# S5 output stage: full-height state matmuls over a zero-padded weight tile, with the S5 and Winograd pools re-budgeted

A Trainium2 kernel in Tile, reviewed for correctness before it was run.

## The reference

~~~python
import jax, jax.numpy as jnp
from jax import lax
import numpy as np
D_MODEL = 1024
BATCH = 1
SEQ = 1024
DEPTH = 1
CHUNK = 64
EPS = 1e-6
D_FF = 2816
S5_WIDTH = D_MODEL
S5_GROUP = 16
S5_GROUPS = S5_WIDTH // S5_GROUP
S5_STATE = 64
D_INNER = 2 * D_MODEL
SSD_HEADDIM = 64
SSD_HEADS = D_INNER // SSD_HEADDIM
SSD_GROUPS = 8
SSD_HPG = SSD_HEADS // SSD_GROUPS
SSD_STATE = 128
CONV_K = 4
CONV_DIM = D_INNER + 2 * SSD_GROUPS * SSD_STATE
N_BRANCH = 2
IN_SPLITS = (S5_WIDTH, D_INNER, CONV_DIM, SSD_HEADS, N_BRANCH * D_MODEL)
D_IN = S5_WIDTH + D_INNER + CONV_DIM + SSD_HEADS + N_BRANCH * D_MODEL
kernel_name = "hybrid_s5_ssd_gated_macaron"
def rmsnorm(x, g):
    xf = x.astype(jnp.float32)
    y = xf * lax.rsqrt(jnp.mean(xf * xf, axis=-1, keepdims=True) + EPS)
    return (y * g.astype(jnp.float32)).astype(x.dtype)
def swiglu(h, w_gate, w_up, w_down):
    return (jax.nn.silu(h @ w_gate) * (h @ w_up)) @ w_down
def s5_branch(u, A_re, A_im, log_dt, B_re, B_im, C_re, C_im, d_skip, w_glu, b_glu):
    f32 = jnp.float32
    bsz, L, _ = u.shape
    uf = u.astype(f32).reshape(bsz, L, S5_GROUPS, S5_GROUP)
    dt = jnp.exp(log_dt.astype(f32))[:, None]
    lr, li = A_re.astype(f32), A_im.astype(f32)
    mag = jnp.exp(lr * dt)
    ar, ai = mag * jnp.cos(li * dt), mag * jnp.sin(li * dt)
    den = lr * lr + li * li
    cr = ((ar - 1.0) * lr + ai * li) / den
    ci = (ai * lr - (ar - 1.0) * li) / den
    Br, Bi = B_re.astype(f32), B_im.astype(f32)
    bbr = cr[..., None] * Br - ci[..., None] * Bi
    bbi = cr[..., None] * Bi + ci[..., None] * Br
    bu_r = jnp.einsum('blgm,gnm->blgn', uf, bbr)
    bu_i = jnp.einsum('blgm,gnm->blgn', uf, bbi)
    a_r = jnp.broadcast_to(ar, bu_r.shape)
    a_i = jnp.broadcast_to(ai, bu_i.shape)
    def combine(e1, e2):
        a1r, a1i, b1r, b1i = e1
        a2r, a2i, b2r, b2i = e2
        return (a2r * a1r - a2i * a1i,
                a2r * a1i + a2i * a1r,
                a2r * b1r - a2i * b1i + b2r,
                a2r * b1i + a2i * b1r + b2i)
    _, _, s_r, s_i = lax.associative_scan(combine, (a_r, a_i, bu_r, bu_i), axis=1)
    y = (jnp.einsum('blgn,gmn->blgm', s_r, C_re.astype(f32))
         - jnp.einsum('blgn,gmn->blgm', s_i, C_im.astype(f32)))
    y = y.reshape(bsz, L, S5_WIDTH) + d_skip.astype(f32) * u.astype(f32)
    g = jax.nn.gelu(y)
    out = g * jax.nn.sigmoid(g @ w_glu.astype(f32) + b_glu.astype(f32))
    return out.astype(u.dtype)
def causal_depthwise_conv(x, w, b):
    y = lax.conv_general_dilated(
        x, w[:, None, :].astype(x.dtype), window_strides=(1,),
        padding=[(CONV_K - 1, 0)], dimension_numbers=('NWC', 'WIO', 'NWC'),
        feature_group_count=CONV_DIM)
    return y + b.astype(x.dtype)
def ssd_branch(z, xbc, dt_raw, conv_w, conv_b, A_log, dt_bias, d_head, norm_w):
    f32 = jnp.float32
    bsz, L, _ = z.shape
    nc = L // CHUNK
    xbc = jax.nn.silu(causal_depthwise_conv(xbc, conv_w, conv_b))
    xs, Bm, Cm = jnp.split(xbc, [D_INNER, D_INNER + SSD_GROUPS * SSD_STATE], axis=-1)
    x = xs.reshape(bsz, nc, CHUNK, SSD_GROUPS, SSD_HPG, SSD_HEADDIM).astype(f32)
    Bm = Bm.reshape(bsz, nc, CHUNK, SSD_GROUPS, SSD_STATE).astype(f32)
    Cm = Cm.reshape(bsz, nc, CHUNK, SSD_GROUPS, SSD_STATE).astype(f32)
    dt = jax.nn.softplus(dt_raw.astype(f32) + dt_bias.astype(f32))
    dt = dt.reshape(bsz, nc, CHUNK, SSD_GROUPS, SSD_HPG)
    A = -jnp.exp(A_log.astype(f32)).reshape(SSD_GROUPS, SSD_HPG)
    a_cum = jnp.cumsum(dt * A, axis=2)
    seg = a_cum[:, :, :, None] - a_cum[:, :, None]
    mask = jnp.tril(jnp.ones((CHUNK, CHUNK), dtype=bool))[:, :, None, None]
    Lmat = jnp.exp(jnp.where(mask, seg, -jnp.inf))
    cb = jnp.einsum('bcign,bcjgn->bcijg', Cm, Bm)
    w = cb[..., None] * Lmat * dt[:, :, None]
    y_diag = jnp.einsum('bcijgk,bcjgkp->bcigkp', w, x)
    decay_to_end = jnp.exp(a_cum[:, :, -1:] - a_cum)
    xw = x * (decay_to_end * dt)[..., None]
    states = jnp.einsum('bclgn,bclgkp->bcgkpn', Bm, xw)
    chunk_decay = jnp.exp(a_cum[:, :, -1])
    def step(h, inp):
        dec, s = inp
        return dec[..., None, None] * h + s, h
    h0 = jnp.zeros((bsz, SSD_GROUPS, SSD_HPG, SSD_HEADDIM, SSD_STATE), f32)
    _, prev = lax.scan(step, h0, (jnp.moveaxis(chunk_decay, 1, 0), jnp.moveaxis(states, 1, 0)))
    prev = jnp.moveaxis(prev, 0, 1)
    y_off = jnp.einsum('bcign,bcgkpn->bcigkp', Cm, prev) * jnp.exp(a_cum)[..., None]
    y = y_diag + y_off + d_head.astype(f32).reshape(SSD_GROUPS, SSD_HPG)[:, :, None] * x
    y = y.reshape(bsz, L, D_INNER).astype(z.dtype)
    return rmsnorm(y * jax.nn.silu(z), norm_w)
def setup_inputs(seed: int = 0) -> dict:
    key = jax.random.key(seed)
    ks = iter(jax.random.split(key, 40))
    f32 = jnp.float32
    def nrm(shape, scale):
        return jax.random.normal(next(ks), shape, f32) * scale
    def gain(shape):
        return 1.0 + nrm(shape, 0.02)
    Dp = DEPTH
    x = jax.random.normal(next(ks), (BATCH, SEQ, D_MODEL), f32)
    inp = {"x": x}
    inp["ffn1_norm"] = gain((Dp, D_MODEL))
    inp["ffn1_w_gate"] = nrm((Dp, D_MODEL, D_FF), D_MODEL ** -0.5)
    inp["ffn1_w_up"] = nrm((Dp, D_MODEL, D_FF), D_MODEL ** -0.5)
    inp["ffn1_w_down"] = nrm((Dp, D_FF, D_MODEL), D_FF ** -0.5)
    inp["mix_norm"] = gain((Dp, D_MODEL))
    inp["w_in"] = nrm((Dp, D_MODEL, D_IN), D_MODEL ** -0.5)
    inp["conv_w"] = nrm((Dp, CONV_K, CONV_DIM), CONV_K ** -0.5)
    inp["conv_b"] = nrm((Dp, CONV_DIM), 0.02)
    inp["s5_A_re"] = -0.5 + nrm((Dp, S5_GROUPS, S5_STATE), 0.01)
    inp["s5_A_im"] = jnp.pi * jnp.arange(S5_STATE, dtype=f32) + nrm((Dp, S5_GROUPS, S5_STATE), 0.01)
    inp["s5_log_dt"] = jax.random.uniform(next(ks), (Dp, S5_GROUPS), f32,
                                          np.log(0.001), np.log(0.1))
    inp["s5_B_re"] = nrm((Dp, S5_GROUPS, S5_STATE, S5_GROUP), (2 * S5_GROUP) ** -0.5)
    inp["s5_B_im"] = nrm((Dp, S5_GROUPS, S5_STATE, S5_GROUP), (2 * S5_GROUP) ** -0.5)
    inp["s5_C_re"] = nrm((Dp, S5_GROUPS, S5_GROUP, S5_STATE), S5_STATE ** -0.5)
    inp["s5_C_im"] = nrm((Dp, S5_GROUPS, S5_GROUP, S5_STATE), S5_STATE ** -0.5)
    inp["s5_D"] = nrm((Dp, S5_WIDTH), 1.0)
    inp["s5_w_glu"] = nrm((Dp, S5_WIDTH, S5_WIDTH), S5_WIDTH ** -0.5)
    inp["s5_b_glu"] = nrm((Dp, S5_WIDTH), 0.02)
    inp["ssd_A_log"] = jnp.log(jax.random.uniform(next(ks), (Dp, SSD_HEADS), f32, 1.0, 16.0))
    dt0 = jnp.exp(jax.random.uniform(next(ks), (Dp, SSD_HEADS), f32, np.log(0.001), np.log(0.1)))
    inp["ssd_dt_bias"] = dt0 + jnp.log(-jnp.expm1(-dt0))
    inp["ssd_D"] = gain((Dp, SSD_HEADS))
    inp["ssd_norm"] = gain((Dp, D_INNER))
    inp["w_proj_s5"] = nrm((Dp, S5_WIDTH, D_MODEL), S5_WIDTH ** -0.5)
    inp["w_proj_ssd"] = nrm((Dp, D_INNER, D_MODEL), D_INNER ** -0.5)
    inp["b_gate"] = nrm((Dp, N_BRANCH * D_MODEL), 0.02)
    inp["w_out"] = nrm((Dp, D_MODEL, D_MODEL), D_MODEL ** -0.5)
    inp["ffn2_norm"] = gain((Dp, D_MODEL))
    inp["ffn2_w_gate"] = nrm((Dp, D_MODEL, D_FF), D_MODEL ** -0.5)
    inp["ffn2_w_up"] = nrm((Dp, D_MODEL, D_FF), D_MODEL ** -0.5)
    inp["ffn2_w_down"] = nrm((Dp, D_FF, D_MODEL), D_FF ** -0.5)
    inp["final_norm"] = gain((D_MODEL,))
    return inp
def reference(x, ffn1_norm, ffn1_w_gate, ffn1_w_up, ffn1_w_down, mix_norm, w_in,
              conv_w, conv_b, s5_A_re, s5_A_im, s5_log_dt, s5_B_re, s5_B_im,
              s5_C_re, s5_C_im, s5_D, s5_w_glu, s5_b_glu, ssd_A_log, ssd_dt_bias,
              ssd_D, ssd_norm, w_proj_s5, w_proj_ssd, b_gate, w_out,
              ffn2_norm, ffn2_w_gate, ffn2_w_up, ffn2_w_down, final_norm):
    split_at = [sum(IN_SPLITS[:i + 1]) for i in range(len(IN_SPLITS) - 1)]
    for i in range(DEPTH):
        x = x + 0.5 * swiglu(rmsnorm(x, ffn1_norm[i]), ffn1_w_gate[i], ffn1_w_up[i], ffn1_w_down[i])
        h = rmsnorm(x, mix_norm[i])
        proj = h @ w_in[i]
        u_s5, z, xbc, dt_raw, gate_logits = jnp.split(proj, split_at, axis=-1)
        y_s5 = s5_branch(u_s5, s5_A_re[i], s5_A_im[i], s5_log_dt[i], s5_B_re[i], s5_B_im[i],
                         s5_C_re[i], s5_C_im[i], s5_D[i], s5_w_glu[i], s5_b_glu[i])
        y_ssd = ssd_branch(z, xbc, dt_raw, conv_w[i], conv_b[i], ssd_A_log[i], ssd_dt_bias[i],
                           ssd_D[i], ssd_norm[i])
        gates = jax.nn.sigmoid(gate_logits + b_gate[i])
        g_s5, g_ssd = jnp.split(gates, 2, axis=-1)
        merged = g_s5 * (y_s5 @ w_proj_s5[i]) + g_ssd * (y_ssd @ w_proj_ssd[i])
        x = x + merged @ w_out[i]
        x = x + 0.5 * swiglu(rmsnorm(x, ffn2_norm[i]), ffn2_w_gate[i], ffn2_w_up[i], ffn2_w_down[i])
    return rmsnorm(x, final_norm)
_drawn_inputs = setup_inputs
def setup_inputs(seed=0):
    import zlib
    import numpy as np
    out = dict(_drawn_inputs(seed))
    spreads = {}
    factors = {'ffn1_norm': 5.45,
     'mix_norm': 3.554,
     'conv_b': 19.461,
     's5_A_re': 64.0,
     's5_A_im': 32.192,
     's5_log_dt': 32.544,
     's5_B_re': 45.496,
     's5_B_im': 45.48,
     's5_C_re': 44.8,
     's5_C_im': 45.032,
     's5_b_glu': 200.0,
     'ssd_D': 200.0,
     'ssd_norm': 36.941,
     'b_gate': 27.779,
     'ffn2_norm': 26.46,
     'final_norm': 24.4}
    for name, (base, spread) in spreads.items():
        noise = np.random.default_rng([zlib.crc32(name.encode()), seed]).standard_normal(out[name].shape)
        drawn = base * np.exp(spread * noise) if base else spread * noise
        out[name] = __import__('jax').numpy.asarray(drawn.astype(out[name].dtype))
    for name, factor in factors.items():
        out[name] = (out[name] * factor).astype(out[name].dtype)
    return out
~~~

## The kernel before

This version failed with a data race:

~~~text
PsumBankConflict: PSUM bank conflict (core 0): PE WRITE(py_1645_7760) and the earlier PE WRITE(py_1645_7760) both use PSUM bank 6, partitions 0-31, and nothing orders them: the earlier instruction is PE instruction #3639 and engine PE is only synchronized with PE instructions through #3622. PSUM collision: two Tensor Engine matmuls from different row tiles (stationary operands at SBUF partitions 0 and 64, tiling mode 64x128) write the same PSUM bank quadrant (partitions 0-127 and 0-127) without ordering. The PE array runs different row tiles of one tiling mode concurrently; on trn2 this is NRT error 1004 (PSUM_COLLISION) at 4 or more fp32 columns per matmul and silently wrong sums at 1-2 columns. Order the two with a semaphore wait, or put them on different banks. (neuron-cc's scheduler fences such pairs, in a pass concourse does not run; Tile serializes the accesses to each PSUM bank.)
Prior Instruction I-7763 :  PE Matmult wait:S[Pool_49]>=308 out=[dt.float32@py_1645_7760_set:[[512, 128], [1, 128]]] in=[dt.float32@wo_1620_7679_set+512:[[1024, 64], [1, 128]], dt.float32@sp_1639_7747_set:[[512, 64], [1, 128]]] start_tensor_calc=False stop_tensor_calc=True tile_size=(64, 128) tile_position=(0, 0) 
[cut]
~~~

Parts that the change does not touch are left out, as marked.

~~~python
from contextlib import ExitStack
import concourse.bass as bass
import concourse.tile as tile
from concourse import mybir
F32 = mybir.dt.float32
F32R = mybir.dt.float32r
I32 = mybir.dt.int32
AF = mybir.ActivationFunctionType
ALU = mybir.AluOpType
PSUM = bass.MemoryType.PSUM
DRAM = bass.MemoryType.DRAM
D = 1024
L = 1024
KT = 8
NH = 2
TW = 512
DFF = 2816
NF = DFF // 128
EPS = 1e-6
NG = 8
UPLAIN = 4
S5T = 5
NPL1, NPL2 = 6, 1
NCH = 8
NCONST, NCP = 528, 272
# ... lines 26 to 32 left out
MAGIC = 12582912.0
# ... lines 34 to 39 left out
class Block:
    def __init__(self, tc, I, ctx):
        self.tc, self.nc, self.I, self.ctx = tc, tc.nc, I, ctx
        nc = self.nc
        pool = lambda name, bufs, **kw: ctx.enter_context(tc.tile_pool(name=name, bufs=bufs, reuse_waits="tile", **kw))
# ... lines 45 to 51 left out
        self.consts = cp.tile([128, NCP], F32, name="consts")
# ... lines 53 to 56 left out
        self.ones = cp.tile([128, 128], F32, name="ones")
        nc.gpsimd.memset(self.ones, 1.0)
        self.gains = cp.tile([128, 4 * KT], F32, name="gains")
        nc.scalar.dma_start(out=self.gains, in_=I["gains"])
        self.bgate = cp.tile([128, 16], F32, name="bgate")
        nc.scalar.dma_start(out=self.bgate, in_=I["bgate"])
        self.bglu = cp.tile([128, 8], F32, name="bglu")
# ... lines 64 to 66 left out
        self.magic = cp.tile([128, 8], I32, name="magic")
# ... lines 68 to 71 left out
    def pool(self, name, bufs, **kw):
        return self.tc.tile_pool(name=name, bufs=bufs, reuse_waits="tile", **kw)
    def unit(self, src):
        nc = self.nc
        raw = self.wp.tile([128, 1024], F32, name=self.nm("wraw"), tag="raw", bufs=2)
        nc.sync.dma_start(out=raw, in_=src)
        res = []
        for i in range(2):
            r = raw[:, i * TW:(i + 1) * TW]
            hi = self.wp.tile([128, TW], F32R, name=self.nm("whi"), tag="whi", bufs=3)
            nc.scalar.copy(hi, r)
            lo = self.wp.tile([128, TW], F32R, name=self.nm("wlo"), tag="wlo", bufs=3)
# ... lines 84 to 91 left out
    def split(self, src, pool, tag, bufs=None):
        nc = self.nc
        kw = dict(bufs=bufs) if bufs else {}
        hi = pool.tile([128, TW], F32R, name=self.nm(tag + "h"), tag=tag + "h", **kw)
        nc.scalar.copy(hi, src)
        lo = pool.tile([128, TW], F32R, name=self.nm(tag + "l"), tag=tag + "l", **kw)
        nc.vector.tensor_tensor(out=lo, in0=src, in1=hi.bitcast(F32), op=ALU.subtract)
        return hi, lo
    def rstd_bcast(self, sums, n, rbs=None):
        nc, p = self.nc, self.np_
        w = 4 * len(sums)
        pst = self.psB.tile([128, w], F32, name=self.nm("pst"), tag="b")
# ... lines 104 to 108 left out
        col = lambda nme, dt=F32: p.tile([128, 8], dt, name=self.nm(nme), tag=nme, bufs=2)[:, 0:w]
# ... lines 110 to 122 left out
        for i in range(len(sums)):
            dg = p.tile([128, TW], F32, name=self.nm("dg"), tag="ndg", bufs=2)
            self.tt(dg.rearrange("p (t i) -> p t i", t=4), bc(self.ident, 4, 1), bc(y[:, 4 * i:4 * i + 4], 128, 2),
                    ALU.mult)
            psr = self.psB.tile([128, TW], F32, name=self.nm("psr"), tag="b")
            nc.tensor.matmul(psr, lhsT=self.ones, rhs=dg, start=True, stop=True)
            rb = rbs[i] if rbs else p.tile([128, TW], F32, name=self.nm("rb"), tag="nrb", bufs=2)
# ... lines 130 to 132 left out
    def sumsq(self, sums, x, k):
        nc = self.nc
        if k in (0, KT - 1):
            sums.append(self.np_.tile([128, TW], F32, name=self.nm("ss"), tag="nss" if k == 0 else "nsl", bufs=2))
            nc.scalar.activation(sums[-1], x, AF.Square)
        else:
            sq = self.np_.tile([128, TW], F32, name=self.nm("sq"), tag="nsq", bufs=2)
            nc.scalar.activation(sq, x, AF.Square)
            self.tt(sums[0], sums[0], sq, ALU.add, nc.gpsimd)
    def norm(self, x, gidx, rp, by_half=False):
# ... lines 143 to 145 left out
        rb = [rp.tile([128, TW], F32, name=self.nm("rbm"), tag="rbm", bufs=2) for _ in range(NH)]
        def one(k, hf):
            gc = self.gains[:, gidx * KT + k:gidx * KT + k + 1]
            hi = self.hp.tile([128, TW], F32R, name=self.nm("hh"), tag="hh", bufs=16)
            nc.scalar.activation(hi, x[k][hf], AF.Copy, scale=gc)
            lo = self.hp.tile([128, TW], F32R, name=self.nm("hl"), tag="hl", bufs=16)
# ... lines 152 to 165 left out
    def lin(self, u, h, by_half=False):
        res = [self.psA.tile([128, TW], F32, name=self.nm("ps"), tag="a") for _ in range(NH)]
# ... lines 168 to 175 left out
    def down(self, src, act, by_half=False):
        for hfs in ([(0,), (1,)] if by_half else [(0, 1)]):
            for i in range(2):
                for j, (hi, lo) in enumerate(self.unit(src[i])):
                    for m in range(4 * i + 2 * j, 4 * i + 2 * j + 2):
                        for hf in hfs:
                            ps = self.psA.tile([128, TW], F32, name=self.nm("pd"), tag="a")
# ... lines 183 to 186 left out
    def wino_prep(self, h, rb, tp, pool, keep=None):
        G, A, S, M = self.nc.gpsimd, ALU.add, ALU.subtract, ALU.mult
        self.ops = {"B11": h[0][:4], "B21": h[0][4:], "B22": h[1][4:], "T4": h[1][:4], "T1": [], "T2": [], "T3": []}
        ops = self.ops
        p2 = [tp.tile([128, TW], F32, name=self.nm("p2"), tag="p2", bufs=2) for _ in range(NH)]
# ... lines 192 to 194 left out
        for k in range(4):
            q = []
            for i, hf in ((0, 1), (0, 0), (1, 1), (1, 0)):
                hi, lo = h[hf][k + 4 * i]
                t = tp.tile([128, TW], F32, name=self.nm("tb"), tag=f"tb{i}{hf}", bufs=1 if (i, hf) != (1, 0) else 4)
# ... lines 200 to 228 left out
    def wsplit(self, src):
        hi = self.wp.tile([128, TW], F32R, name=self.nm("whi"), tag="whi", bufs=3)
        self.nc.scalar.copy(hi, src)
        lo = self.wp.tile([128, TW], F32R, name=self.nm("wlo"), tag="wlo", bufs=3)
        self.tt(lo, src, hi.bitcast(F32), ALU.subtract)
        return hi, lo
    def wino(self, src, ops, fp, cbufs=8):
        nc, G = self.nc, self.nc.gpsimd
        A, S = ALU.add, ALU.subtract
        raw = []
        for i in range(2):
            r = self.wp.tile([128, 1024], F32, name=self.nm("wraw"), tag="raw", bufs=2)
# ... lines 241 to 243 left out
        s1, s2, s3 = (fp.tile([128, TW], F32, name=self.nm("ws"), tag="ws", bufs=3) for _ in range(3))
# ... lines 245 to 247 left out
        tmp = lambda: fp.tile([128, TW], F32, name=self.nm("ct"), tag="ct", bufs=cbufs)
        def prod(w, b):
            ps = self.psA.tile([128, TW], F32, name=self.nm("pw"), tag="a")
# ... lines 251 to 283 left out
    def ffn_chunk(self, c, x, h, rb, pre, fp, tp, step, w0=None):
        nc = self.nc
        M = ALU.mult
        src = [self.I[pre + s][2 * c:2 * c + 2] for s in ("gate", "up")]
        act = [[None] * 2 for _ in range(NH)]
        for ft in range(2):
            sil = []
            for hf, pg in enumerate(self.lin(w0 if w0 and ft == 0 else self.unit(src[0][ft]), h, w0 and ft == 0)):
                s = tp.tile([128, TW], F32, name=self.nm("sil"), tag="sil", bufs=2)
# ... lines 293 to 299 left out
        self.ffn_down(c, x, pre, act, step=step)
    def ffn_down(self, c, x, pre, act, final=False, step=None):
        for m, hf, ps in self.down(self.I[pre + "down"][2 * c:2 * c + 2], act, final):
            self.stt(x[m][hf], ps, 0.5, x[m][hf], ALU.mult, ALU.add)
            if step and m % 2 and hf:
                step()
    def ffn_wino(self, chunks, x, rb, pre, fp, tp):
        nc = self.nc
        M = ALU.mult
# ... lines 309 to 324 left out
    def ffn(self, x, h, rb, pre, nplain, after, side=None, w0=None):
        NC = NF // 2
# ... lines 327 to 350 left out
    def exp(self, tmp, out, x):
        M, A, S = ALU.mult, ALU.add, ALU.subtract
# ... lines 353 to 370 left out
    def mix_consts(self, cp):
        nc, I = self.nc, self.I
        self.convw = cp.tile([128, 160], F32, name="convw")
        nc.sync.dma_start(out=self.convw, in_=I["convw"])
        self.ssdn = cp.tile([128, 16], F32, name="ssdn")
        nc.sync.dma_start(out=self.ssdn, in_=I["ssdn"])
        self.dhead = cp.tile([128, 16], F32, name="dhead")
        nc.sync.dma_start(out=self.dhead, in_=I["dhead"])
        nc.vector.tensor_scalar(out=self.dhead, in0=self.dhead, scalar1=0.5, scalar2=None, op0=ALU.mult)
        cm = cp.tile([128, 5, 256], F32, name="cm")
        nc.sync.dma_start(out=cm, in_=self.cmD)
        self.dth, self.acum, self.ea, self.dec, self.de = (cm[:, i] for i in range(5))
    def ssd_dt_in(self, h, rb, tp):
        nc, I = self.nc, self.I
        size = lambda nme: 512 if nme in ("dtT", "et", "ek", "eq", "eb") else 288 if nme == "spe" else 256
        self.tmp = lambda nme, n=512, dt=F32: tp.tile([128, size(nme)], dt, name=self.nm(nme), tag=nme,
                                                      bufs=2 if nme == "dtT" else 1)[:, 0:n]
        wd = self.wp.tile([128, 2 * TW], F32, name="wdt", tag="raw", bufs=2)[:, 0:256]
        nc.sync.dma_start(out=wd, in_=I["wdt"])
        whi = self.wp.tile([128, TW], F32R, name="wdth", tag="whi", bufs=3)[:, 0:256]
        nc.scalar.copy(whi, wd)
        wlo = self.wp.tile([128, TW], F32R, name="wdtl", tag="wlo", bufs=3)[:, 0:256]
        self.tt(wlo, wd, whi.bitcast(F32), ALU.subtract)
        dtT = []
        for hf in range(NH):
            ps = self.psA.tile([128, TW], F32, name=self.nm("psdt"), tag="a")
# ... lines 397 to 402 left out
    def ssd_dt(self, dtT, cp):
        nc, I = self.nc, self.I
        M, A, S = ALU.mult, ALU.add, ALU.subtract
# ... lines 406 to 412 left out
        pt = self.psB.tile([128, TW], F32, name=self.nm("pt"), tag="b")
# ... lines 414 to 438 left out
        self.dth = cp.tile([128, n], F32, name="dth")
        self.ts(self.dth, v, 0.5, M)
        self.tt(r3(v), r3(v), bc(aneg, NCH, 1), M)
        pc = self.psB.tile([128, TW], F32, name=self.nm("pc"), tag="b")
        nc.tensor.matmul(pc[:, 0:n], lhsT=self.tri, rhs=v, start=True, stop=True)
        nc.tensor.matmul(pc[:, n:2 * n], lhsT=self.ones, rhs=v, start=True, stop=True)
        pd = self.psB.tile([128, TW], F32, name=self.nm("pcd"), tag="b")
        nc.tensor.matmul(pd[:, 0:n], lhsT=suf, rhs=v, start=True, stop=True)
        nc.tensor.matmul(pd[:, n:2 * n], lhsT=tric, rhs=v, start=True, stop=True)
        self.acum = cp.tile([128, n], F32, name="acum")
        nc.scalar.copy(self.acum, pd[:, n:2 * n])
        pa = self.psB.tile([128, TW], F32, name=self.nm("pa"), tag="b")
# ... lines 451 to 454 left out
        self.acD = self.dr.tile([NCH * NG, 512], F32, name="acD")
# ... lines 456 to 458 left out
        dec3 = cp.tile([128, 3 * n], F32, name="dec3")
# ... lines 460 to 465 left out
        self.cmD = self.dr.tile([128, 5, n], F32, name="cmD")
# ... lines 467 to 469 left out
    def ssd_in(self, g, h, sp):
        nc = self.nc
        M, A = ALU.mult, ALU.add
        out = {}
        for key, u, t in (("x0", XS0 + 2 * g, 2 * g), ("x1", XS0 + 2 * g + 1, 2 * g + 1), ("B", B0 + g, 16 + g),
# ... lines 475 to 479 left out
            for hf, ps in enumerate(self.lin(w, h)):
                xp = sp.tile([128, TW + 3], F32, name=self.nm("xp"), tag="xp", bufs=2)
# ... lines 482 to 487 left out
                v = sp.tile([128, TW], F32, name=self.nm("xbc"), tag="xbc" + key, bufs=4 if key[0] == "x" else 3)
# ... lines 489 to 491 left out
                th = sp.tile([128, TW], F32, name=self.nm("th"), tag="th", bufs=2)
# ... lines 493 to 497 left out
    def ssd_scan(self, g, xb, sp):
        nc, pe = self.nc, self.nc.tensor
        M, A, S = ALU.mult, ALU.add, ALU.subtract
        st = None
        for c in range(NCH):
# ... lines 503 to 507 left out
            e = self.spB.tile([128, 512], F32, name=self.nm("e"), tag="e", bufs=3)
# ... lines 509 to 512 left out
            T = self.psB.tile([128, TW], F32, name=self.nm("T"), tag="b")
            pe.matmul(T[:, 384:512], lhsT=Bt[:, sl], rhs=Ct[:, sl], start=True, stop=True)
            pe.transpose(T[:, 0:128], x0[:, sl], self.ident)
            pe.transpose(T[:, 128:256], x1[:, sl], self.ident)
            pe.transpose(T[:, 256:384], Bt[:, sl], self.ident)
            cb = sp.tile([128, 128], F32, name=self.nm("cb"), tag="cb", bufs=2)
            self.stt(cb, T[:, 384:512], 0.25, self.tri, M, M)
            xdt = sp.tile([128, 256], F32, name=self.nm("xdt"), tag="xdt", bufs=2)
            self.tt(h4(xdt), h4(T[:, 0:256]), bc(self.dth[:, col], 64, 2), M)
            self.tt(h4(e), h4(e), bc(cb, 4, 1), M)
            Y = self.psB.tile([128, TW], F32, name=self.nm("Y"), tag="b")
            for hh in range(4):
                q = slice(hh * 64, (hh + 1) * 64)
                pe.matmul(Y[:, q], lhsT=e[:, hh * 128:(hh + 1) * 128], rhs=xdt[:, q], start=True, stop=True)
            if c:
                pe.matmul(Y[:, 256:512], lhsT=Ct[:, sl], rhs=st, start=True, stop=True)
            Z = self.psB.tile([128, TW], F32, name=self.nm("Z"), tag="b")
            if c < NCH - 1:
                bt = sp.tile([128, 128], F32, name=self.nm("bt"), tag="bt", bufs=2)
                nc.scalar.activation(bt, T[:, 256:384], AF.Copy, scale=0.5)
                xw = sp.tile([128, 256], F32, name=self.nm("xw"), tag="xw", bufs=2)
                self.tt(h4(xw), h4(xdt), bc(self.de[:, col], 64, 2), M, eng=nc.gpsimd)
                pe.matmul(Z[:, 0:256], lhsT=bt, rhs=xw, start=True, stop=True)
                new = sp.tile([128, 256], F32, name=self.nm("st"), tag="st", bufs=2)
                if c == 0:
                    nc.scalar.copy(new, Z[:, 0:256])
                else:
                    self.tt(h4(new), h4(st), bc(self.dec[:, col], 64, 2), M, eng=nc.gpsimd)
                    self.tt(new, Z[:, 0:256], new, A)
            y = sp.tile([128, 256], F32, name=self.nm("y"), tag="y", bufs=2)
# ... lines 543 to 547 left out
            for i, xt in enumerate((x0, x1)):
                pe.transpose(Z[:, 256 + i * 128:384 + i * 128], y[:, i * 128:(i + 1) * 128], self.ident)
                self.stt(xt[:, sl], xt[:, sl], self.dhead[:, 2 * g + i:2 * g + i + 1],
                         Z[:, 256 + i * 128:384 + i * 128], M, A)
            if c < NCH - 1:
                st = new
    def ssd_z(self, g):
        out = [[None] * 2 for _ in range(NH)]
        for hf in range(NH):
            for i in range(2):
                z = self.spB.tile([128, TW], F32, name=self.nm("z"), tag="z", bufs=4)
                self.nc.sync.dma_start(out=z, in_=self.zD[2 * g + i, hf])
                out[hf][i] = z
        return out
    def ssd_y(self, g, z, xb, sp):
        nc = self.nc
        M, A, S = ALU.mult, ALU.add, ALU.subtract
        out = [[None] * 2 for _ in range(NH)]
        for hf in range(NH):
            for i in range(2):
# ... lines 568 to 571 left out
                sq = sp.tile([128, TW], F32, name=self.nm("sq"), tag="th", bufs=2)
                nc.scalar.activation(sq, zz, AF.Square)
                self.tt(self.sss[hf], self.sss[hf], sq, A, eng=nc.gpsimd)
                hi = self.spB.tile([128, TW], F32R, name=self.nm("yh"), tag="yh", bufs=4)
                nc.scalar.activation(hi, zz, AF.Copy, scale=gcol)
                lo = self.spB.tile([128, TW], F32R, name=self.nm("yl"), tag="yl", bufs=4)
# ... lines 578 to 580 left out
    def ssd_proj(self, g, y, acc, ap):
        nc = self.nc
        for m, hf, ps in self.down(self.I["w_pssd"][2 * g:2 * g + 2], y):
            if g == 0:
                acc[m][hf] = ap.tile([128, TW], F32, name=self.nm("acc"), tag="acc")
# ... lines 586 to 588 left out
    def ssd(self, h, acc, sp, ap, cp):
        nc = self.nc
        self.sss = []
        for hf in range(NH):
            s = ap.tile([128, TW], F32, name=f"sss{hf}", bufs=1)
            nc.gpsimd.memset(s, 0.0)
            self.sss.append(s)
        xb = self.ssd_in(0, h, sp)
        for g in range(NG):
            z = self.ssd_z(g)
            nxt = self.ssd_in(g + 1, h, sp) if g + 1 < NG else None
            with self.tc.high_priority(2000):
                self.ssd_scan(g, xb, sp)
            y = self.ssd_y(g, z, xb, sp)
            self.ssd_proj(g, y, acc, ap)
            xb = nxt
    def cmul(self, p, outr, outi, ar, ai, br, bi, shape, eng=None, tag="cm", neg=False):
        M, A, S = ALU.mult, ALU.add, ALU.subtract
# ... lines 607 to 610 left out
        def tmp():
            t = p.tile([128, n], F32, name=self.nm(tag), tag=tag, bufs=3)
# ... lines 613 to 628 left out
    def s5_params(self, p, p2):
        nc, I, pe = self.nc, self.I, self.nc.tensor
        M, A, S = ALU.mult, ALU.add, ALU.subtract
        G = nc.gpsimd
        col = lambda nme: p.tile([128, 32], F32, name=nme)
        par = p.tile([128, 96], F32, name="s5par")
        nc.scalar.dma_start(out=par, in_=I["s5par"])
        lr, li, ldt = par[:, 0:32], par[:, 32:64], par[:, 64:96]
        dt, mag, th, k, r = col("s5dt"), col("s5mag"), col("s5th"), col("s5k"), col("s5r")
        tmp = lambda nme, n, dt=F32: p.tile([128, 32], dt, name=self.nm(nme), tag=nme, bufs=1)
        self.exp(tmp, dt, ldt)
        self.tt(mag, lr, dt, M)
        self.exp(tmp, mag, mag)
        self.tt(th, li, dt, M)
        self.ts(k, th, INV2PI, M, MAGIC, A)
        self.ts(k, k, MAGIC, S)
        self.stt(r, k, -PI2A, th, M, A)
        self.stt(r, k, -PI2B, r, M, A)
        self.stt(r, k, -PI2C, r, M, A)
# ... lines 648 to 663 left out
        pwr, pwi = (p.tile([128, 32, 9], F32, name=n) for n in ("pwr", "pwi"))
        pdr, pdi = (p.tile([128, 32, 8], F32, name=n) for n in ("pdr", "pdi"))
# ... lines 666 to 692 left out
        rr, ri = (p.tile([128, 10, 32], F32, name=n) for n in ("s5rr", "s5ri"))
# ... lines 694 to 708 left out
        self.m8D = self.dr.tile([128, 32], F32, name="m8D")
        nc.scalar.dma_start(out=self.m8D, in_=mag)
        dsk = p.tile([128, 8], F32, name="s5dsk")
        nc.scalar.dma_start(out=dsk, in_=I["s5D"])
        bbds = [[p.tile([128, 4, 2, 16], F32, name=f"bbd{j}{i}") for i in range(2)] for j in range(2)]
        kpad = p.tile([128, 256], F32, name="kpad")
        for b in bbds[0] + bbds[1] + [kpad]:
            G.memset(b, 0.0)
        self.winD = self.dr.tile([8, 128, 2, 512], F32, name="winD")
        self.woD = self.dr.tile([8, 128, 2, 4, 128], F32, name="woD")
        self.kD = self.dr.tile([8, 128, 256], F32, name="kD")
        self.eD = self.dr.tile([8, 128, 2, 512], F32, name="eD")
        def build(ft):
            pr = slice(4 * ft, 4 * ft + 4)
            BC = p2.tile([128, 4, 4, 16], F32, name=self.nm("BC"), tag="BC", bufs=1)
            nc.gpsimd.dma_start(out=BC, in_=I["s5BC"][ft])
            yield
            Br, Bi, Cr, Ci = (BC[:, i] for i in range(4))
            bb = p2.tile([128, 2, 4, 16], F32, name=self.nm("bb"), tag="bb", bufs=2)
            self.cmul(p2, bb[:, 0], bb[:, 1], bc(cr[:, pr], 16, 2), bc(ci[:, pr], 16, 2), Br, Bi, [128, 4, 16], G, "cb")
            win = p2.tile([128, 2, 4, 8, 16], F32, name=self.nm("win"), tag="win", bufs=2)
# ... lines 730 to 732 left out
            wc = p2.tile([128, 2, 4, 9, 16], F32, name=self.nm("wc"), tag="wc", bufs=2)
            self.cmul(p2, wc[:, 0], wc[:, 1], bc(pwr[:, pr], 16, 3), bc(pwi[:, pr], 16, 3), bc(Cr, 9, 2), bc(Ci, 9, 2),
                      [128, 4, 9, 16], None, "cv", neg=True)
            nc.gpsimd.dma_start(out=self.woD[ft], in_=wc.rearrange("p r q t m -> p r q (t m)")[:, :, :, 16:144])
            bbd = bbds[ft % 2]
            for i in range(2):
                for g2 in range(2):
                    G.tensor_copy(bbd[i][g2 * 64:(g2 + 1) * 64, :, g2, :], bb[g2 * 64:(g2 + 1) * 64, i])
            yield
            E = p2.tile([128, 2, 4, 128], F32, name=self.nm("E"), tag="E", bufs=2)
            nc.vector.memset(E[:, 0, :, 0:1], 1.0)
            nc.vector.memset(E[:, 1, :, 0:1], 0.0)
            for s_ in range(7):
                w = 1 << s_
                self.cmul(p2, E[:, 0, :, w:2 * w], E[:, 1, :, w:2 * w], E[:, 0, :, 0:w], E[:, 1, :, 0:w],
                          bc(rr[:, 3 + s_, pr], w, 2), bc(ri[:, 3 + s_, pr], w, 2), [128, 4, w], None, "ce")
            nc.gpsimd.dma_start(out=self.eD[ft], in_=E.rearrange("p r q c -> p r (q c)"))
            yield
            return win, wc, bbd
        def store(ft, win, wc, bbd):
            wt = p2.tile([128, 2, 512], F32, name=self.nm("wt"), tag="wt", bufs=1)
            for i in range(2):
                ps = self.psB.tile([128, TW], F32, name=self.nm("pw"), tag="b")
                for q in range(4):
                    pe.transpose(ps[:, q * 128:(q + 1) * 128], win[:, i, q].rearrange("p j m -> p (j m)"), self.ident)
                nc.scalar.copy(wt[:, i], ps)
            nc.scalar.dma_start(out=self.winD[ft], in_=wt)
            pk = self.psB.tile([128, TW], F32, name=self.nm("pk"), tag="b")
            for q in range(4):
                for i in range(2):
                    pe.matmul(pk[32 * q:32 * q + 32, 0:128], lhsT=bbd[i][:, q].rearrange("p a b -> p (a b)"),
                              rhs=wc[:, i, q, 0:8, :].rearrange("p t m -> p (t m)"), start=(i == 0), stop=(i == 1))
            nc.scalar.copy(kpad[:, 128:256], pk[:, 0:128])
            self.stt(kpad[:, 128:144], self.mask16, dsk[:, ft:ft + 1], kpad[:, 128:144], M, A)
            nc.gpsimd.dma_start(out=self.kD[ft], in_=kpad)
        prev = None
        for ft in range(9):
# ... lines 770 to 773 left out
    def s5_load(self, ft, p):
        nc = self.nc
        win = p.tile([128, 2, 512], F32, name=self.nm("win"), tag="win", bufs=1)
        nc.sync.dma_start(out=win, in_=self.winD[ft])
        K = p.tile([128, 8, 128], F32, name=self.nm("K"), tag="K", bufs=1)
        src = self.kD[ft].rearrange("(g m) c -> m g c", m=16)
        for j in range(8):
            nc.sync.dma_start(out=K[16 * j:16 * j + 16], in_=src[:, :, 128 - 16 * j:256 - 16 * j])
        wo = p.tile([128, 2, 4, 128], F32, name=self.nm("wo"), tag="wo", bufs=1)
        nc.sync.dma_start(out=wo, in_=self.woD[ft])
        E = p.tile([128, 2, 512], F32, name=self.nm("E"), tag="E", bufs=1)
        nc.sync.dma_start(out=E, in_=self.eD[ft])
        uT = p.tile([128, L], F32, name=self.nm("uT"), tag="uT", bufs=1)
        nc.sync.dma_start(out=uT, in_=self.uD[ft])
        return win, K, wo, E, uT
    def s5_consts(self, p):
        nc = self.nc
        self.mask01 = p.tile([128, 128], F32, name="mask01")
        nc.gpsimd.memset(self.mask01, 1.0)
        nc.gpsimd.memset(self.mask01[:, 0:1], 0.0)
        self.m8 = p.tile([128, 32], F32, name="m8")
        nc.sync.dma_start(out=self.m8, in_=self.m8D)
    def s5_scan(self, ft, recs, p):
        nc, pe = self.nc, self.nc.tensor
        M, A, S = ALU.mult, ALU.add, ALU.subtract
        win, K, wo, E, uT = recs
        us = uT.rearrange("p (c j) -> p j c", j=8)
        uc = p.tile([128, L], F32, name=self.nm("uc"), tag="uc", bufs=2)
        for b in range(2):
            ps = self.psB.tile([128, TW], F32, name=self.nm("pu"), tag="b")
            for j in range(4):
                pe.transpose(ps[:, j * 128:(j + 1) * 128], us[:, 4 * b + j, :], self.ident)
            nc.scalar.copy(uc.rearrange("c (g j m) -> c j g m", g=8, j=8)[:, 4 * b:4 * b + 4],
                           ps.rearrange("c (j g m) -> c j g m", j=4, g=8))
        U = p.tile([128, 8, 128], F32, name=self.nm("U"), tag="U", bufs=1)
        for b in range(2):
            ps = self.psB.tile([128, TW], F32, name=self.nm("pv"), tag="b")
            for g in range(4):
                gg = 4 * b + g
                pe.transpose(ps[:, g * 128:(g + 1) * 128], uc[:, gg * 128:(gg + 1) * 128], self.ident)
            nc.scalar.copy(U[:, 4 * b:4 * b + 4, :].rearrange("p g c -> p (g c)"), ps)
        sin = []
        for i in range(2):
            ps = self.psB.tile([128, TW], F32, name=self.nm("psi"), tag="b")
            for q in range(4):
                for g2 in range(2):
                    pe.matmul(ps[64 * g2:64 * g2 + 64, q * 128:(q + 1) * 128],
                              lhsT=win[:, i, q * 128 + 64 * g2:q * 128 + 64 * g2 + 64], rhs=U[:, 2 * q + g2, :],
                              start=True, stop=True)
            sin.append(ps)
        tl = lambda: p.tile([128, TW], F32, name=self.nm("s5t"), tag="s5t", bufs=S5T)
# ... lines 825 to 829 left out
        self.tt(pi, Er, sin[1], M)
        self.tt(pr, pr, t1, A, nc.gpsimd)
        self.tt(pi, pi, t2, S, nc.gpsimd)
        m8 = tl()
        q3 = lambda a: a.rearrange("p (q c) -> p q c", q=4)
        self.tt(q3(m8), bc(self.mask01, 4, 1), bc(self.m8[:, 4 * ft:4 * ft + 4], 128, 2), M, nc.gpsimd)
        qr, qi = tl(), tl()
        nc.vector.tensor_tensor_scan(out=qr, data0=m8, data1=pr, initial=0.0, op0=M, op1=A)
        nc.vector.tensor_tensor_scan(out=qi, data0=m8, data1=pi, initial=0.0, op0=M, op1=A)
        sp_ = []
        for i in range(2):
            s = p.tile([128, TW], F32, name=self.nm("sp"), tag="s5s", bufs=2)
            nc.gpsimd.memset(q3(s)[:, :, 0:1], 0.0)
            sp_.append(s)
        x1, x2 = tl(), tl()
        self.tt(x1, Er, qr, M)
        self.tt(x2, Ei, qi, M)
        self.tt(q3(sp_[0])[:, :, 1:128], q3(x1)[:, :, 0:127], q3(x2)[:, :, 0:127], S, nc.gpsimd)
        x3, x4 = tl(), tl()
        self.tt(x3, Er, qi, M)
        self.tt(x4, Ei, qr, M)
        self.tt(q3(sp_[1])[:, :, 1:128], q3(x3)[:, :, 0:127], q3(x4)[:, :, 0:127], A, nc.gpsimd)
        yc = p.tile([128, L], F32, name=self.nm("yc"), tag="uc", bufs=2)
        for b in range(2):
            ps = self.psB.tile([128, TW], F32, name=self.nm("py"), tag="b")
            for qq in range(2):
                q = 2 * b + qq
                for g2 in range(2):
                    g = 2 * q + g2
                    o = ps[:, qq * 256 + g2 * 128:qq * 256 + g2 * 128 + 128]
                    r = slice(64 * g2, 64 * g2 + 64)
                    pe.matmul(o, lhsT=U[:, g, :], rhs=K[:, g, :], start=True, stop=False)
                    for i in range(2):
                        pe.matmul(o, lhsT=sp_[i][r, q * 128:(q + 1) * 128], rhs=wo[r, i, q, :], start=False, stop=i == 1)
            nc.scalar.copy(yc.rearrange("c (j g m) -> c g j m", g=8, j=8)[:, 4 * b:4 * b + 4],
                           ps.rearrange("c (g j m) -> c g j m", g=4, j=8))
        gt = p.tile([128, L], F32, name=self.nm("gt"), tag="uc", bufs=2)
        for b in range(2):
            ps = self.psB.tile([128, TW], F32, name=self.nm("pg"), tag="b")
            for j in range(4):
                pe.transpose(ps[:, j * 128:(j + 1) * 128], yc[:, (4 * b + j) * 128:(4 * b + j + 1) * 128], self.ident)
            nc.scalar.activation(gt.rearrange("p (c j) -> p j c", j=8)[:, 4 * b:4 * b + 4, :],
                                 ps.rearrange("p (j c) -> p j c", j=4), AF.Gelu_apprx_tanh)
        nc.scalar.dma_start(out=self.gD[ft], in_=gt)
    def pre_phase(self, h):
        nc, I = self.nc, self.I
        M, A = ALU.mult, ALU.add
        w = I["w_in"]
        rb = self.rb
        keep = self.dr.tile([4, 2, 128, TW], F32, name="keepD")
        self.uD = self.dr.tile([8, 128, L], F32, name="uD")
        self.zD = self.dr.tile([16, NH, 128, TW], F32, name="zD")
        self.thD = self.dr.tile([16, NH, 128, TW], F32, name="thD")
        with self.pool("dtp", 1, side="right") as dtp:
            self.ssd_dt(self.ssd_dt_in(h, rb, dtp), dtp)
        with self.pool("wtm", 1) as wt, self.pool("s5m", 1, side="right") as p:
            self.s5_consts(p)
            with self.pool("tbm", 1) as tb, self.pool("ftm", 1) as fp:
                gen = self.wino_prep(h, rb, tb, wt, keep)
                next(gen)
                for u in range(UPLAIN):
                    for hf, ps in enumerate(self.lin(self.unit(w[U0 + u]), h)):
                        t = fp.tile([128, TW], F32, name=self.nm("ue"), tag="ue", bufs=2)
                        self.tt(t, ps, rb[hf], M)
                        nc.sync.dma_start(out=self.uD[u, :, hf * TW:(hf + 1) * TW], in_=t)
                    next(gen, None)
            with self.pool("wxm", 1) as wx:
                jobs = [("u", i) for i in range(UPLAIN, 8, 2)] + [("z", i) for i in range(0, 16, 2)] + \
                    [("g", i) for i in range(0, 16, 2)]
                def job(kind, u):
                    u0 = {"u": U0, "z": Z0, "g": G0}[kind] + u
                    for i, hf, c in self.wino(w[u0:u0 + 2], self.ops, wx, 6):
                        self.tt(c, c, rb[hf], M)
                        if kind == "u":
                            nc.sync.dma_start(out=self.uD[u + i, :, hf * TW:(hf + 1) * TW], in_=c)
                        elif kind == "z":
                            th = wx.tile([128, TW], F32, name=self.nm("th"), tag="th", bufs=2)
                            nc.scalar.activation(th, c, AF.Tanh, scale=0.5)
                            self.stt(c, th, 1.0, c, A, M)
                            nc.sync.dma_start(out=self.zD[u + i, hf], in_=c)
                        else:
                            nc.scalar.activation(c, c, AF.Tanh, scale=0.5, bias=self.bgate[:, u + i:u + i + 1])
                            nc.scalar.dma_start(out=self.thD[u + i, hf], in_=c)
                n = 0
                for ft in range(8):
                    recs = self.s5_load(ft, p)
                    with self.tc.high_priority(3000):
                        self.s5_scan(ft, recs, p)
                    while n * 8 < (ft + 1) * len(jobs):
                        job(*jobs[n])
                        n += 1
        for k in range(4):
            for j in range(2):
                nc.gpsimd.dma_start(out=h[1][k][j], in_=keep[k, j])
    def glu(self, p, yp):
        nc = self.nc
        M, A, S = ALU.mult, ALU.add, ALU.subtract
        g = [[None] * KT for _ in range(NH)]
        for k in range(KT):
            raw = p.tile([128, L], F32, name=self.nm("graw"), tag="graw", bufs=2)
            nc.sync.dma_start(out=raw, in_=self.gD[k])
            for hf in range(NH):
                g[hf][k] = self.split(raw[:, hf * TW:(hf + 1) * TW], self.hp, "h")
        y = [[None] * KT for _ in range(NH)]
        for m in range(KT):
            w = self.unit(self.I["w_glu"][m])
            for hf, ps in enumerate(self.lin(w, g)):
                th = p.tile([128, TW], F32, name=self.nm("gl"), tag="gl", bufs=2)
                nc.scalar.activation(th, ps, AF.Tanh, scale=0.5, bias=self.bglu[:, m:m + 1])
                gg = p.tile([128, TW], F32, name=self.nm("gg"), tag="gg", bufs=2)
                self.tt(gg, g[hf][m][0].bitcast(F32), g[hf][m][1].bitcast(F32), A, nc.gpsimd)
                self.stt(th, th, 1.0, gg, A, M)
                hi = yp.tile([128, TW], F32R, name=self.nm("ysh"), tag="ysh", bufs=16)
                nc.scalar.activation(hi, th, AF.Copy, scale=0.5)
                lo = yp.tile([128, TW], F32R, name=self.nm("ysl"), tag="ysl", bufs=16)
                self.stt(lo, th, 0.5, hi.bitcast(F32), M, S)
                y[hf][m] = (hi, lo)
        return y
    def merge(self, y, acc, p):
        nc = self.nc
        M, A, S = ALU.mult, ALU.add, ALU.subtract
        out = [[None] * KT for _ in range(NH)]
        for m in range(KT):
            w = self.unit(self.I["w_ps5"][m])
            for hf, ps in enumerate(self.lin(w, y)):
                t = p.tile([128, TW], F32, name=self.nm("mt"), tag="gl", bufs=2)
                nc.sync.dma_start(out=t, in_=self.thD[m, hf])
                self.stt(t, t, 1.0, ps, A, M)
                a = acc[m][hf]
                t1 = p.tile([128, TW], F32, name=self.nm("mt"), tag="gg", bufs=2)
                nc.sync.dma_start(out=t1, in_=self.thD[8 + m, hf])
                self.tt(a, a, self.sss[hf], M)
                self.stt(a, t1, 1.0, a, A, M)
                self.tt(t, t, a, A, nc.gpsimd)
                hi = self.hp.tile([128, TW], F32R, name=self.nm("mh"), tag="hh")
                nc.scalar.activation(hi, t, AF.Copy, scale=0.5)
                lo = self.hp.tile([128, TW], F32R, name=self.nm("ml"), tag="hl")
# ... lines 967 to 969 left out
    def block(self, out):
        nc, I = self.nc, self.I
        def xtiles(p, src):
            x = [[p.tile([128, TW], F32, name=self.nm("x"), tag=f"x{m}{hf}") for hf in range(NH)] for m in range(KT)]
            for hf in range(NH):
                for m in range(KT):
                    nc.sync.dma_start(out=x[m][hf], in_=src[m, hf])
            return x
        self.dr = self.ctx.enter_context(self.tc.tile_pool(name="dr", bufs=1, space=DRAM))
        xD = self.dr.tile([KT, NH, 128, TW], F32, name="xD")
        self.gD = self.dr.tile([KT, 128, L], F32, name="gD")
        rbp = self.ctx.enter_context(self.pool("rbp", 1))
        with self.pool("hp", 16) as self.hp:
            with self.pool("x1", 1, side="right") as xp:
                w0 = self.unit(I["f1gate"][0])
                x = xtiles(xp, I["x"])
                with self.pool("n1", 1) as self.np_:
                    h, rb = self.norm(x, 0, rbp, by_half=True)
                h, self.rb = self.ffn(x, h, rb, "f1", NPL1, lambda: self.norm(x, 1, rbp), self.s5_params, w0)
                for m in range(KT):
                    for hf in range(NH):
                        nc.scalar.dma_start(out=xD[m, hf], in_=x[m][hf])
            self.pre_phase(h)
            with self.pool("acc", 16) as ap:
                acc = [[None] * NH for _ in range(KT)]
                with self.pool("cm", 1) as cm:
                    self.mix_consts(cm)
                    with self.pool("sp", 2) as sp, self.pool("spB", 2, side="right") as self.spB:
                        self.ssd(h, acc, sp, ap, cm)
                    with self.pool("nrm", 1) as self.np_:
                        self.rstd_bcast([[s] for s in self.sss], 2 * D, self.sss)
                with self.pool("yp", 16) as yp, self.pool("gp", 2) as gp:
                    y = self.glu(gp, yp)
                    mg = self.merge(y, acc, gp)
            f2 = self.ctx.enter_context(self.pool("f2", 1, side="right"))
            x = xtiles(f2, xD)
            self.hp = f2
            with self.pool("n3", 1) as self.np_:
                for m in range(KT):
                    for hf, ps in enumerate(self.lin(self.unit(I["w_out"][m]), mg)):
# ... lines 1010 to 1012 left out
    def last_norm(self, x, out):
        nc, G = self.nc, self.nc.gpsimd
        for hf in range(NH):
            ss = []
            on_pool = (0, 2, 4, 5, 6) if hf == 0 else (1, 4)
            gain = lambda m: self.gains[:, 3 * KT + m:3 * KT + m + 1]
            for m in range(KT):
                self.sumsq(ss, x[m][hf], m)
                if m in on_pool:
                    nc.scalar.activation(x[m][hf], x[m][hf], AF.Copy, scale=gain(m))
            with self.tc.high_priority(200):
                rb = self.rstd_bcast([ss], D)[0]
            for m in range(KT):
# ... lines 1026 to 1028 left out
                else:
                    self.stt(xm, xm, gain(m), rb, ALU.mult, ALU.mult)
                nc.sync.dma_start(out=out[m, hf], in_=xm)
def lay_cols(v):
    import numpy as np
    v = np.asarray(v)
    return np.ascontiguousarray(v.reshape(-1, 128).T)
def lay_unit(w, cols=None):
    import numpy as np
    if cols is not None:
        w = w[:, cols]
# ... lines 1040 to 1042 left out
def lay_down(w):
    import numpy as np
    f = w.shape[0] // 256
    return np.ascontiguousarray(
        w.reshape(f, 2, 128, 2, 2, 256).transpose(0, 3, 2, 4, 1, 5).reshape(2 * f, 128, 1024))
def layout(a):
    import numpy as np
    f32 = np.float32
    a = {k: np.asarray(v) for k, v in a.items()}
# ... lines 1052 to 1090 left out
def kernel(**inputs):
    import numpy as np
    import concourse.bacc as _bacc
    from concourse.bass_utils import run_bass_kernel_spmd as _run
    ins = layout(inputs)
    nc = _bacc.Bacc("TRN2", target_bir_lowering=False, num_devices=1)
    arrays, aps = {}, {}
    for name, arr in ins.items():
        arrays[f"in_{name}"] = arr
        aps[name] = nc.dram_tensor(f"in_{name}", arr.shape, mybir.dt.from_np(arr.dtype), kind="ExternalInput").ap()
    out = nc.dram_tensor("out_0", (KT, NH, 128, TW), F32, kind="ExternalOutput").ap()
    with tile.TileContext(nc, schedule_with_timeline_sim=True) as tc:
        with ExitStack() as ctx:
            Block(tc, aps, ctx).block(out)
    r = _run(nc, [arrays], core_ids=[0])
# ... lines 1106 to 1108 left out
~~~

## The change

The S5 output product used four 64-row stationary operands per group pair, which put different row tiles of the PE array onto one PSUM bank. The change places the two groups' output weights block-diagonally in a persistent, zero-filled tile of 256 columns. One 128-row matmul per real or imaginary part then serves both groups, and the two direct-term matmuls accumulate on top. To pay for the wider tile, the S5 pool opens only after the Winograd preparation pools close, and the job pool gives up one `ct` buffer and one `th` buffer.

~~~diff
--- before.py
+++ after.py
@@ -778,17 +778,21 @@
         K = p.tile([128, 8, 128], F32, name=self.nm("K"), tag="K", bufs=1)
         src = self.kD[ft].rearrange("(g m) c -> m g c", m=16)
         for j in range(8):
             nc.sync.dma_start(out=K[16 * j:16 * j + 16], in_=src[:, :, 128 - 16 * j:256 - 16 * j])
-        wo = p.tile([128, 2, 4, 128], F32, name=self.nm("wo"), tag="wo", bufs=1)
-        nc.sync.dma_start(out=wo, in_=self.woD[ft])
+        wo = self.wo
+        for g2 in range(2):
+            nc.sync.dma_start(out=wo[64 * g2:64 * g2 + 64, :, :, 128 * g2:128 * g2 + 128],
+                                in_=self.woD[ft, 64 * g2:64 * g2 + 64])
         E = p.tile([128, 2, 512], F32, name=self.nm("E"), tag="E", bufs=1)
         nc.sync.dma_start(out=E, in_=self.eD[ft])
         uT = p.tile([128, L], F32, name=self.nm("uT"), tag="uT", bufs=1)
         nc.sync.dma_start(out=uT, in_=self.uD[ft])
         return win, K, wo, E, uT
     def s5_consts(self, p):
         nc = self.nc
+        self.wo = p.tile([128, 2, 4, 256], F32, name="wo")
+        nc.gpsimd.memset(self.wo, 0.0)
         self.mask01 = p.tile([128, 128], F32, name="mask01")
         nc.gpsimd.memset(self.mask01, 1.0)
         nc.gpsimd.memset(self.mask01[:, 0:1], 0.0)
         self.m8 = p.tile([128, 32], F32, name="m8")
@@ -853,15 +857,15 @@
         for b in range(2):
             ps = self.psB.tile([128, TW], F32, name=self.nm("py"), tag="b")
             for qq in range(2):
                 q = 2 * b + qq
+                for i in range(2):
+                    pe.matmul(ps[:, qq * 256:qq * 256 + 256], lhsT=sp_[i][:, q * 128:(q + 1) * 128], rhs=wo[:, i, q, :],
+                              start=(i == 0), stop=False)
                 for g2 in range(2):
                     g = 2 * q + g2
-                    o = ps[:, qq * 256 + g2 * 128:qq * 256 + g2 * 128 + 128]
-                    r = slice(64 * g2, 64 * g2 + 64)
-                    pe.matmul(o, lhsT=U[:, g, :], rhs=K[:, g, :], start=True, stop=False)
-                    for i in range(2):
-                        pe.matmul(o, lhsT=sp_[i][r, q * 128:(q + 1) * 128], rhs=wo[r, i, q, :], start=False, stop=i == 1)
+                    pe.matmul(ps[:, qq * 256 + g2 * 128:qq * 256 + g2 * 128 + 128], lhsT=U[:, g, :], rhs=K[:, g, :],
+                              start=False, stop=(g2 == 1))
             nc.scalar.copy(yc.rearrange("c (j g m) -> c g j m", g=8, j=8)[:, 4 * b:4 * b + 4],
                            ps.rearrange("c (g j m) -> c g j m", g=4, j=8))
         gt = p.tile([128, L], F32, name=self.nm("gt"), tag="uc", bufs=2)
         for b in range(2):
@@ -881,10 +885,9 @@
         self.zD = self.dr.tile([16, NH, 128, TW], F32, name="zD")
         self.thD = self.dr.tile([16, NH, 128, TW], F32, name="thD")
         with self.pool("dtp", 1, side="right") as dtp:
             self.ssd_dt(self.ssd_dt_in(h, rb, dtp), dtp)
-        with self.pool("wtm", 1) as wt, self.pool("s5m", 1, side="right") as p:
-            self.s5_consts(p)
+        with self.pool("wtm", 1) as wt:
             with self.pool("tbm", 1) as tb, self.pool("ftm", 1) as fp:
                 gen = self.wino_prep(h, rb, tb, wt, keep)
                 next(gen)
                 for u in range(UPLAIN):
@@ -892,19 +895,20 @@
                         t = fp.tile([128, TW], F32, name=self.nm("ue"), tag="ue", bufs=2)
                         self.tt(t, ps, rb[hf], M)
                         nc.sync.dma_start(out=self.uD[u, :, hf * TW:(hf + 1) * TW], in_=t)
                     next(gen, None)
-            with self.pool("wxm", 1) as wx:
+            with self.pool("wxm", 1) as wx, self.pool("s5m", 1, side="right") as p:
+                self.s5_consts(p)
                 jobs = [("u", i) for i in range(UPLAIN, 8, 2)] + [("z", i) for i in range(0, 16, 2)] + \
                     [("g", i) for i in range(0, 16, 2)]
                 def job(kind, u):
                     u0 = {"u": U0, "z": Z0, "g": G0}[kind] + u
-                    for i, hf, c in self.wino(w[u0:u0 + 2], self.ops, wx, 6):
+                    for i, hf, c in self.wino(w[u0:u0 + 2], self.ops, wx, 5):
                         self.tt(c, c, rb[hf], M)
                         if kind == "u":
                             nc.sync.dma_start(out=self.uD[u + i, :, hf * TW:(hf + 1) * TW], in_=c)
                         elif kind == "z":
-                            th = wx.tile([128, TW], F32, name=self.nm("th"), tag="th", bufs=2)
+                            th = wx.tile([128, TW], F32, name=self.nm("th"), tag="th", bufs=1)
                             nc.scalar.activation(th, c, AF.Tanh, scale=0.5)
                             self.stt(c, th, 1.0, c, A, M)
                             nc.sync.dma_start(out=self.zD[u + i, hf], in_=c)
                         else:
~~~

## The check

The check is the build for the chip, then a run in the instruction-level simulator with its race detector on. The run must end, and the outputs must be finite and agree with the reference within bounds. The ways it can end:

A. it passes
B. a data race: two accesses to the same memory (SBUF, PSUM or DRAM) that nothing orders, a PSUM bank conflict among them
C. a semaphore race: a wait that different increments can meet, or an increment or clear that is not ordered with a wait and can change what the wait sees
D. deadlock or hang: instructions wait on each other for ever, whether the build finds the cycle, the simulator stops, or the run times out
E. NaN or inf turns up in an output or on the way
F. wrong values: finite, but they differ from the reference by more than the check allows
G. a read of memory that was never written or still holds another tile's data, or an access out of bounds
H. the build refuses the kernel: no space, an operand or instruction that the hardware rules do not allow, or a check of the builder such as low-precision accumulation
I. the chip stops the program with an error

## The review, before the run

**PSUM bank of `py`, the old failure.** Every matmul into `ps` now has a 128-partition stationary operand. These are `sp_[i][:, q*128:(q+1)*128]` with `wo[:, i, q, :]`, and `U[:, g, :]` with `K[:, g, :]`. All use one row tile, so the PE runs them in order and the reported collision has no partner left. The other partial-array matmuls in view (`psi` with M=64, `pk` with M=32) keep K=128 and write disjoint quadrants.

**Written bits.** For each `qq`, the `i == 0` matmul has `start=True` and covers columns `qq*256` to `qq*256+255`. The `i == 1` matmul and both K matmuls accumulate onto columns whose bits are set. The `start=True` of `qq=1` clears the bits of the whole bank, but `qq=0` is complete by then and its data stays. The Trainium skill page on PSUM says that only bits are cleared.

**Stop flag.** Only `g2 == 1` carries `stop`, so the last matmul on columns 0-127 of each pair has none. On the chip `last_mm` has no effect (same page), and the bank's group is closed before the next `start`. A stricter per-column group check is the only way this could matter.

**Block placement.** Partition half `g2` receives `woD[ft, 64*g2:64*g2+64]` in columns `128*g2` to `128*g2+127`, and the rest stays zero from `memset(self.wo, 0.0)`. The output column `qq*256 + g2*128` therefore sums only group `g2`'s 64 states. That matches the old `o` slices and the evacuation `"c (g j m) -> c g j m"`. Both DMA sides are `[64, 2, 4, 128]`.

**Initialisation.** `sp_` is complete: column 0 of each `q` is memset and columns 1-127 are written by the two subtract/add operations. The new cross terms are finite values times zero.

**Reuse of `wo` over eight trips.** It was a `bufs=1` tile per trip and is now one tile for all trips. The load for `ft+1` is traced after the scan of `ft`, so Tile sees a write after the PE reads. The reload writes the same blocks, so the zero blocks survive. The memset precedes both DMAs as a tracked overwrite.

**SBUF space.** `wo` grows from 4 KiB to 8 KiB per partition. `wxm` loses one `ct` (2 KiB) and one `th` (2 KiB). The `wxm` plus `s5m` total is unchanged at about 69 KiB, and that combination built before. The preparation phase no longer holds `s5m`. Closing order is legal: `s5m` on the right closes before `wxm`.

**Moved pool.** `s5_consts` still precedes the first `s5_load`, and nothing in the preparation loop uses `p`. `s5m` may overlap the end of the `ftm` region, and its tiles then wait on `ue` tiles, which do not depend on S5.

**DRAM order.** `uD[4..7]` come from the first two jobs. After `ft=0`, `n*8 < 18` runs three jobs, so they are traced before `s5_load(4)`.

**Slots.** `th` is written and consumed within one `z` iteration, so one buffer only serialises. `ct` at 5 deserves the least trust, because most of the body of `wino` is not shown. Each yielded tile's consumers are traced before the generator resumes. A Winograd recombination needs about four live tiles: the first product or running sum, a second sum, and outputs. Five should hold; a body needing six would deadlock at build.

**Numerics.** Only the summation order changes, in fp32. The chunk algebra checks out: `a^(t+1)` in `wo`, a Toeplitz `K` with zeros for negative lag, and states shifted by one chunk. With `s5_log_dt` scaled to about -75 and below, the state terms are negligible beside the skip term.

Chances: A 81%, B 4%, C 1%, D 4%, E 1%, F 4%, G 2%, H 3%, I 0%.

Forecast: A

## The result

The version passed the check.

## Why

**The old collision.** The earlier version failed because stationary operands at partitions 0 and 64 wrote one bank as different row tiles, with `tile_size=(64, 128)`. Both stationary operands now span 128 partitions: `lhsT=sp_[i][:, q * 128:(q + 1) * 128]` and `lhsT=U[:, g, :]`. One row tile is left, so the reported kind of pair no longer exists in `py`. The two runs decide this: the old form raised `PsumBankConflict`, and the new one passed with the race detector on.

**Accumulation in one bank.** For each `qq`, `start=(i == 0)` opens all 256 columns, and the second state matmul and the two K matmuls add to them. The start at `qq=1` clears the written bits of the whole bank, but all four matmuls of `qq=0` precede it in code order and nothing adds to those columns later. Running both `qq` state loops before any K matmul would break this. On a chip, K at `qq=0` would then overwrite the state sum.

**Missing stop.** With `stop=(g2 == 1)`, the last matmul on the lower 128 columns of each pair carries no stop. The pass shows that the build and the simulator accept this.

**Zero padding.** Each load fills only `wo[64 * g2:64 * g2 + 64, :, :, 128 * g2:128 * g2 + 128]`. The other two blocks get their zeros once, from `nc.gpsimd.memset(self.wo, 0.0)`. Every trip rewrites the same blocks, so the zeros last for all eight trips. Without the memset the matmul would read bytes that were never written, or bytes that still belong to an earlier tile, and the simulator refuses either read (not run).

The full-height contraction also needs every row of `sp_[i]` finite. Column 0 of each `q` is memset, and the two GpSimd operations write columns 1 to 127.

**Reuse of `wo`.** One tile now serves all trips. The load for `ft+1` is traced after the scan of `ft`, so Tile makes the DMA wait for the PE reads. The memset comes before the first load in code order.

**Space and slots.** In the code shown, `wo` grows from 4 to 8 KiB per partition, while `ct` 6 to 5 and `th` 2 to 1 give back 4 KiB. The pass shows that the layout fits and that five `ct` slots do not deadlock. It does not show whether the old counts, or the old place of `s5m`, would also have fitted.

**What is not settled.** The value check hardly tests the state path. `s5_log_dt` times 32.544 lies between about -225 and -75, so `dt` is at most about 1e-32 and the state terms vanish beside the skip term.

That skip term enters through K, by `kpad[:, 128:144]` and `dsk`. Swapped blocks in `wo` would give finite values within any ordinary bound (not run). On a chip, had K come first and the state matmul carried the start, the skip term would be lost and the error large (not run). The correct placement of `wo` therefore rests on reading the indices.

## On a chip

No chip run is shown. By the Trainium skill page on PSUM, an ordering mistake between engines on one bank and quadrant can raise a collision error, and a mistake in the accumulate flags can give wrong numbers with no error; the code read here shows neither, but silicon has not confirmed it. The page on ScalarE says Tanh and Gelu come from fitted tables, so the margin against the bound on a chip is also open.

## The review in hindsight

The forecast was right. The deciding step was "All use one row tile, so the PE runs them in order and the reported collision has no partner left", followed by working through which columns each `start` opens and clears.

One real flaw is an inference left undrawn. The review noted that "the state terms are negligible beside the skip term" but used it only as reassurance on numerics. The same fact means that the comparison of values could not have caught a misplaced block in `wo` or a lost state sum. It lowers the chance of F, yet it also weakens the pass as proof that the new matmul is correct.

The worry over five `ct` buffers was fairly marked, since most of the body of `wino` is not printed. The estimate of four live tiles was a guess that the successful build bears out only as "no more than five are needed".

## What to carry to other kernels

When two half-height matmuls into one PSUM bank collide as row tiles, a zero-padded full-height operand removes the pair. Check then that the padding is zeroed before the first read and is not overwritten later, and that every row of the other operand is initialised and finite. With several accumulation groups in a bank, list the matmuls in issue order and confirm that each group is complete before the next `start` clears the bank's written bits. Also work out from the inputs how large the changed term is, because agreement with the reference says little about a term that vanishes.
